# A change to a kernel

A Trainium2 kernel in Tile for eight cores. Each change is traced through the code before it is run; then its result is given, and at the end why.

## The inputs

From the reference program:

~~~python
D_MODEL = 1024
BATCH = 1
SEQ = 2048
DEPTH = 1
GRID_W = 64
CTX_LEN = 256
N_MIXERS = 3
N_ATTN_LAYERS = len(range(0, DEPTH, N_MIXERS))
N_LRU_LAYERS = len(range(1, DEPTH, N_MIXERS))
N_CONV_LAYERS = len(range(2, DEPTH, N_MIXERS))
HEAD_DIM = 64
N_HEADS = D_MODEL // HEAD_DIM
N_KV_HEADS = 4
GROUP = N_HEADS // N_KV_HEADS
WINDOW = 128
BLOCK = 128
ROPE_BASE = 10000.0
D_RNN = D_MODEL
LRU_BLOCK_W = 256
N_LRU_BLOCKS = D_RNN // LRU_BLOCK_W
LRU_CONV_W = 4
LRU_CONV_PAD = (LRU_CONV_W // 2, LRU_CONV_W - 1 - LRU_CONV_W // 2)
LRU_C = 8.0
CONV_K = 31
CONV_PAD = (CONV_K // 2, CONV_K // 2)
N_EXPERTS = 16
D_FF_EXPERT = 2 * D_MODEL
EC_CAPACITY_FACTOR = 2
DEEPNORM_ALPHA = (2 * DEPTH) ** 0.25
DEEPNORM_BETA = (8 * DEPTH) ** -0.25
LN_EPS = 1e-5
NEG_INF = -1e30
kernel_name = "hybrid_interleaved_diffusion_trunk"
~~~

The reference program's inputs, by name, type and shape, before any split over the cores:

~~~text
x: bfloat16 [1, 2048, 1024]
c: bfloat16 [1, 1024]
ctx: bfloat16 [1, 256, 1024]
c_ctx: bfloat16 [1024]
ada_w: bfloat16 [1, 1024, 6144]
ada_b: bfloat16 [1, 6144]
ln1_g: bfloat16 [1, 1024]
ln1_b: bfloat16 [1, 1024]
ln2_g: bfloat16 [1, 1024]
ln2_b: bfloat16 [1, 1024]
attn_w_qkv: bfloat16 [1, 1024, 1536]
attn_sink: bfloat16 [1, 16]
attn_w_o: bfloat16 [1, 1024, 1024]
lru_w_in: bfloat16 [0, 1024, 2048]
lru_conv_w: bfloat16 [0, 4, 1024]
lru_conv_b: bfloat16 [0, 1024]
lru_gate_a_w: bfloat16 [0, 2, 4, 256, 256]
lru_gate_a_b: bfloat16 [0, 2, 1024]
lru_gate_x_w: bfloat16 [0, 2, 4, 256, 256]
lru_gate_x_b: bfloat16 [0, 2, 1024]
lru_lambda: bfloat16 [0, 2, 1024]
lru_w_out: bfloat16 [0, 1024, 1024]
conv_w_in: bfloat16 [0, 1024, 2048]
conv_b_in: bfloat16 [0, 2048]
conv_dw_w: bfloat16 [0, 31, 1024]
conv_dw_b: bfloat16 [0, 1024]
conv_ln_g: bfloat16 [0, 1024]
conv_ln_b: bfloat16 [0, 1024]
conv_w_out: bfloat16 [0, 1024, 1024]
conv_b_out: bfloat16 [0, 1024]
moe_router: bfloat16 [1, 1024, 16]
moe_w1: bfloat16 [1, 16, 1024, 2048]
moe_w3: bfloat16 [1, 16, 1024, 2048]
moe_w2: bfloat16 [1, 16, 2048, 1024]
~~~

## The kernel

This version passes the check below.

~~~python
import contextlib
import numpy as np
import concourse.bass as bass
from concourse import mybir
from concourse.replica_groups import get_cc_xor_peer_info
BF = mybir.dt.bfloat16
F32 = mybir.dt.float32
U32 = mybir.dt.uint32
I32 = mybir.dt.int32
ALU = mybir.AluOpType
ACT = mybir.ActivationFunctionType
AX = mybir.AxisListType
ET = mybir.EngineType
ALL = [list(range(8))]
MESH = ("core_a", "core_b", "hbm")
ALPHA = 2.0 ** 0.25
EPS = 1e-5
CAP = 256
NREF = 4
WD = 960
PIECES = [(0, 512), (512, 768), (768, 1024)]
def input_shard_spec():
    return {
        "moe_w1": (None, MESH, None, None),
        "moe_w3": (None, MESH, None, None),
        "moe_w2": (None, MESH, None, None),
    }
def _bf(a):
    import ml_dtypes
    return np.ascontiguousarray(a.astype(ml_dtypes.bfloat16))
def _rope_table():
    n = np.arange(2048)
    inv = 10000.0 ** (-np.arange(16, dtype=np.float64) / 16)
    ang = np.concatenate([(n // 64)[:, None] * inv, (n % 64)[:, None] * inv], axis=-1)
    c, s = np.cos(ang), np.sin(ang)
    return np.concatenate([c, c, -s, s], axis=-1).astype(np.float32)
def _mask_table():
    m = np.zeros((16, 128, 640), np.float32)
    q = np.arange(128)[:, None]
    k = np.arange(128)[None, :]
    for b in range(16):
        m[b, :, 256:384] = np.where((k >= q) & (b > 0), 0, -1e30)
        m[b, :, 512:640] = np.where((k <= q) & (b < 15), 0, -1e30)
    return _bf(m.reshape(2048, 640))
def _consts_bf():
    p = np.arange(128)
    ident = np.eye(128)
    ones = np.ones((128, 128))
    tri = (p[:, None] <= p[None, :]).astype(np.float32)
    iota = np.broadcast_to(p, (128, 128))
    blk = (p[:, None] // 64 == p[None, :] // 64).astype(np.float32)
    e6 = (p[:, None] // 3 == p[None, :] // 64).astype(np.float32)
    pcol = np.broadcast_to(p[:, None], (128, 32))
    gcol = np.broadcast_to(np.arange(16)[None, :, None], (128, 16, 2)).reshape(128, 32)
    return _bf(np.concatenate([ident, ones, tri, iota, blk, e6, pcol, gcol], axis=1))
def _consts_f32():
    p = np.arange(128)
    j = p % 64
    thr0 = np.where(j == 0, 0.0, 2.0 ** (j - 64.0))
    sel2 = np.stack([p == 0, p == 64], axis=1)
    return np.ascontiguousarray(
        np.concatenate([np.ones((128, 128)), sel2, j[:, None], thr0[:, None]], axis=1).astype(np.float32)
    )
def kernel(tc, ins, outs):
    nc = tc.nc
    out = outs[0]
    V, S, G, PE = nc.vector, nc.scalar, nc.gpsimd, nc.tensor
    pid = nc.sync.partition_id()
    off_prev = (pid * 256 + 1920) % 2048
    off_own = pid * 256
    off_next = (pid * 256 + 256) % 2048
    d_rope = nc.inline_tensor(_rope_table(), name="c_rope")
    d_mask = nc.inline_tensor(_mask_table(), name="c_mask")
    d_cb = nc.inline_tensor(_consts_bf(), name="c_bf")
    d_cf = nc.inline_tensor(_consts_f32(), name="c_f32")
    x = ins["x"][0]
    ctx = ins["ctx"][0]
    def order(later, earlier):
        tc.add_manual_dep(
            later.ins, earlier.ins.name,
            mybir.DependencyInfo(mybir.DependencyClass.NoSync, mybir.DependencyReason.DATA), reason="order",
        )
    with (
        tc.tile_pool(name="keep", bufs=1) as keep,
        tc.tile_pool(name="wts", bufs=6) as wpool,
        tc.tile_pool(name="dr", bufs=1, space=bass.MemoryType.DRAM) as dram,
    ):
        cb = keep.tile([128, 832], BF, name="cb")
        cf = keep.tile([128, 132], F32, name="cf")
        ident, ones, tri, iota, blk = (cb[:, i * 128:(i + 1) * 128] for i in range(5))
        e6 = cb[0:6, 640:768]
        agd = dram.tile([2048, 1024], BF, name="agd")
        dense = [dram.tile([2048, b_ - a_], BF, name="dense%d" % i) for i, (a_, b_) in enumerate(PIECES)]
        rows_d = dram.tile([4, 8, 128], F32, name="rows_d")
        rr1 = keep.tile([128, 2, 1024], F32, name="rr1")
        mvk = keep.tile([128, 2, 2], F32, name="mvk")
        rsk = keep.tile([128, 2], F32, name="rsk")
        g2r = keep.tile([128, 1024], F32, name="g2r")
        l1g = keep.tile([128, 1024], BF, name="l1g")
        l1b = keep.tile([128, 1024], BF, name="l1b")
        l2g = keep.tile([128, 1024], BF, name="l2g")
        l2b = keep.tile([128, 1024], BF, name="l2b")
        x2 = keep.tile([128, 2, 1024], BF, name="x2")
        aff = keep.tile([128, 8, 2, 2], F32, name="aff")
        a48 = keep.tile([128, 2, 16, 3], BF, name="a48")
        ares = keep.tile([128, 2, 2, 16], F32, name="ares")
        hb = keep.tile([48, 2, 128], BF, name="hb")
        rt = keep.tile([128, 8, 16], BF, name="rt")
        zt = keep.tile([128, 512], BF, name="zt")
        pw = keep.tile([128, 1], F32, name="pw")
        def load_expert(e):
            lst = {}
            last = None
            for c in range(4):
                for nm in ("moe_w1", "moe_w3"):
                    t = wpool.tile([128, 8, 512], BF, name="wt", tag="wt")
                    nc.sync.dma_start(
                        out=t[:], in_=ins[nm][0, e, :, c * 512:(c + 1) * 512].rearrange("(k p) f -> p k f", p=128)
                    )
                    lst[nm, c] = t
            for c in range(4):
                t = wpool.tile([128, 4, 1024], BF, name="wt", tag="wt")
                last = nc.sync.dma_start(
                    out=t[:], in_=ins["moe_w2"][0, e, c * 512:(c + 1) * 512, :].rearrange("(k p) d -> p k d", p=128)
                )
                lst["moe_w2", c] = t
            return lst, last
        with (
            tc.tile_pool(name="att", bufs=1) as at,
            tc.tile_pool(name="attw", bufs=2) as aw,
            tc.tile_pool(name="psS", bufs=2, space=bass.MemoryType.PSUM) as psS,
            tc.tile_pool(name="psP", bufs=2, space=bass.MemoryType.PSUM) as psP,
            tc.tile_pool(name="psO", bufs=2, space=bass.MemoryType.PSUM) as psO,
            contextlib.ExitStack() as es_,
        ):
            ea = es_.enter_context(tc.tile_pool(name="early", bufs=1))
            ew = es_.enter_context(tc.tile_pool(name="earlyw", bufs=2))
            adv = ins["ada_w"][0].rearrange("(k p) (j r f) -> p k j r f", p=128, j=6, r=8)
            crow = ea.tile([18, 128], BF, name="crow")
            nc.scalar.dma_start(out=crow[0:8, :], in_=ins["c"][0].rearrange("(k p) -> k p", p=128))
            nc.scalar.dma_start(out=crow[8:16, :], in_=ins["c_ctx"].rearrange("(k p) -> k p", p=128))
            adab = ins["ada_b"][0].rearrange("(j r f) -> j r f", j=6, r=8)
            adaw1 = ea.tile([128, 8, 2, 128], BF, name="adaw1")
            for j in range(2):
                nc.sync.dma_start(out=adaw1[:, :, j, :], in_=ins["ada_w"][0][:, bass.ds(pid * 128 + j * 1024, 128)].rearrange("(k p) f -> p k f", p=128))
            nc.scalar.dma_start(out=cb[:], in_=d_cb[:, :])
            nc.sync.dma_start(out=crow[16:18, :], in_=ins["ada_b"][0].rearrange("(j f) -> j f", j=6)[0:2, bass.ds(pid * 128, 128)])
            xt = at.tile([128, 2, 1024], BF, name="xt")
            xc = wpool.tile([128, 4, 1024], BF, name="wt", tag="wt")
            xtiles = [xc[:, 0, :], xc[:, 1, :], xc[:, 2, :], xt[:, 0, :], xt[:, 1, :], xc[:, 3, :]]
            nc.sync.dma_start(out=xt[:], in_=x[bass.ds(off_own, 256), :].rearrange("(a p) d -> p a d", p=128))
            nc.scalar.dma_start(out=xc[:, 0:2, :], in_=ctx.rearrange("(a p) d -> p a d", p=128))
            nc.sync.dma_start(out=xc[:, 2, :], in_=x[bass.ds(off_prev, 128), :])
            nc.sync.dma_start(out=xc[:, 3, :], in_=x[bass.ds(off_next, 128), :])
            wqt = [wpool.tile([128, 8, 512], BF, name="wt", tag="wt") for _ in range(3)]
            wqs = ins["attn_w_qkv"][0].rearrange("(k p) f -> p k f", p=128)
            nc.sync.dma_start(out=wqt[2][:], in_=wqs[:, :, 1024:1536])
            rope = ea.tile([128, 4, 128], F32, name="rope")
            nc.sync.dma_start(out=rope[:, 0, :], in_=d_rope[bass.ds(off_prev, 128), :])
            nc.sync.dma_start(out=rope[:, 1:3, :], in_=d_rope[bass.ds(off_own, 256), :].rearrange("(a p) d -> p a d", p=128))
            nc.sync.dma_start(out=rope[:, 3, :], in_=d_rope[bass.ds(off_next, 128), :])
            for h in range(2):
                nc.sync.dma_start(out=wqt[h][:], in_=wqs[:, :, h * 512:(h + 1) * 512])
            mask = at.tile([128, 2, 640], BF, name="mask")
            nc.sync.dma_start(out=mask[:], in_=d_mask[bass.ds(off_own, 256), :].rearrange("(a p) d -> p a d", p=128))
            sinkb = at.tile([128, 16], BF, name="sinkb")
            nc.sync.dma_start(out=sinkb[:], in_=ins["attn_sink"][0:1, :].to_broadcast([128, 16]))
            adaw2 = wpool.tile([128, 8, 4, 128], BF, name="wt", tag="wt")
            for j in range(4):
                nc.sync.dma_start(out=adaw2[:, :, j, :], in_=ins["ada_w"][0][:, bass.ds(pid * 128 + (j + 2) * 1024, 128)].rearrange("(k p) f -> p k f", p=128))
            brow = ea.tile([1, 4, 128], BF, name="brow")
            nc.sync.dma_start(out=brow[:], in_=ins["ada_b"][0:1, :].rearrange("o (j f) -> o j f", j=6)[:, 2:6, bass.ds(pid * 128, 128)])
            wo = at.tile([128, 8, 1024], BF, name="wo")
            nc.sync.dma_start(out=wo[:], in_=ins["attn_w_o"][0].rearrange("(k p) f -> p k f", p=128))
            for nm, t in (("ln1_g", l1g), ("ln1_b", l1b), ("ln2_g", l2g), ("ln2_b", l2b)):
                nc.sync.dma_start(out=t[:], in_=ins[nm][0:1, :].to_broadcast([128, 1024]))
            nc.sync.dma_start(out=rt[:], in_=ins["moe_router"][0].rearrange("(k p) e -> p k e", p=128))
            nc.sync.dma_start(out=cf[:], in_=d_cf[:, :])
            G.memset(zt[:], 0.0)
            G.memset(pw[:], -0.5)
            qz = at.tile([128, 2, 16, 128], BF, name="qz")
            G.memset(qz[:], 0.0)
            modA = keep.tile([128, 8, 2, 2], F32, name="modA")
            cps = psO.tile([128, 18], BF, name="cps", tag="op")
            PE.transpose(cps[:], crow[:], ident[0:18, 0:18])
            ccol = ea.tile([128, 18], F32, name="ccol")
            V.tensor_copy(ccol[:], cps[:])
            th = ea.tile([128, 16], F32, name="th")
            S.activation(th[:], ccol[:, 0:16], ACT.Tanh, scale=0.5)
            V.tensor_scalar(th[:], th[:], 0.5, 0.5, op0=ALU.mult, op1=ALU.add)
            scol = ea.tile([128, 2, 8], BF, name="scol")
            V.tensor_mul(scol[:].rearrange("p c k -> p (c k)"), th[:], ccol[:, 0:16])
            mps = psO.tile([128, 2, 2], F32, name="mps", tag="op")
            for j in range(2):
                for k in range(8):
                    PE.matmul(mps[:, j, :], adaw1[:, k, j, :], scol[:, :, k], start=k == 0, stop=k == 7)
            mym = ea.tile([128, 2, 2], F32, name="mym")
            V.tensor_tensor(mym[:], mps[:], ccol[:, 16:18].unsqueeze(2).to_broadcast([128, 2, 2]), op=ALU.add)
            V.tensor_scalar(mym[:, 1, :], mym[:, 1, :], 1.0, None, op0=ALU.add)
            with tc.collective(replica_groups=ALL, shared_outs=[modA[:]], sems=1) as cc:
                (r,) = cc.sems
                cc.remote_dma_broadcast_einops(modA[:], mym[:], remote_sem=r, repeat="R p m c -> S p R m c")
                cc.wait_inc(r, 16, acquire=[modA[:]])
            uT = ea.tile([128, 8, 768], BF, name="uT")
            for k in range(8):
                tp = psP.tile([128, 768], BF, name="tp", tag="pt")
                for t in (3, 4, 0, 1, 2, 5):
                    PE.transpose(tp[:, t * 128:(t + 1) * 128], xtiles[t][:, k * 128:(k + 1) * 128], ident)
                if k % 2 == 0:
                    S.activation(uT[:, k, 256:768], tp[:, 256:768], ACT.Identity, bias=modA[:, k, 0, 0:1], scale=modA[:, k, 1, 0:1])
                    S.activation(uT[:, k, 0:256], tp[:, 0:256], ACT.Identity, bias=modA[:, k, 0, 1:2], scale=modA[:, k, 1, 1:2])
                else:
                    V.tensor_scalar(uT[:, k, 256:768], tp[:, 256:768], modA[:, k, 1, 0:1], modA[:, k, 0, 0:1], op0=ALU.mult, op1=ALU.add)
                    V.tensor_scalar(uT[:, k, 0:256], tp[:, 0:256], modA[:, k, 1, 1:2], modA[:, k, 0, 1:2], op0=ALU.mult, op1=ALU.add)
            vt = at.tile([128, 6, 256], BF, name="vt")
            kT = at.tile([128, 2, 768], BF, name="kT")
            def rope_mul(ps3, cosb, s1, s2, nsh):
                ta = ew.tile([128, *nsh, 64], F32, name="ropa", tag="ropa")
                tb = ew.tile([128, *nsh, 64], F32, name="ropb", tag="ropb")
                V.tensor_tensor(ta[:], ps3, cosb, op=ALU.mult)
                V.tensor_tensor(tb[..., 0:32], ps3[..., 32:64], s1, op=ALU.mult)
                V.tensor_tensor(tb[..., 32:64], ps3[..., 0:32], s2, op=ALU.mult)
                return ta, tb
            for tp_ in range(3):
                kv = psS.tile([128, 2, 512], F32, name="kv", tag="sp")
                for i in range(2):
                    t = tp_ * 2 + i
                    for k in range(8):
                        PE.matmul(kv[:, i, :], uT[:, k, t * 128:(t + 1) * 128], wqt[2][:, k, :], start=k == 0, stop=k == 7)
                S.copy(vt[:, tp_ * 2:tp_ * 2 + 2, :], kv[:, :, 256:512])
                kr = ew.tile([128, 2, 4, 64], BF, name="kr", tag="kr")
                if tp_ == 0:
                    S.copy(kr[:].rearrange("p i g d -> p i (g d)"), kv[:, :, 0:256])
                else:
                    rt0 = tp_ * 2 - 2
                    for i in range(2):
                        k3 = kv[:, i, 0:256].rearrange("p (g d) -> p g d", g=4)
                        ta, tb = rope_mul(
                            k3,
                            rope[:, rt0 + i, 0:64].unsqueeze(1).to_broadcast([128, 4, 64]),
                            rope[:, rt0 + i, 64:96].unsqueeze(1).to_broadcast([128, 4, 32]),
                            rope[:, rt0 + i, 96:128].unsqueeze(1).to_broadcast([128, 4, 32]),
                            (4,),
                        )
                        G.tensor_tensor(kr[:, i], ta[:], tb[:], op=ALU.add)
                kp = psP.tile([128, 2, 2, 128], BF, name="kp", tag="pt")
                for i in range(2):
                    for gp in range(2):
                        PE.transpose(kp[:, gp, i, :], kr[:, i, 2 * gp:2 * gp + 2, :].rearrange("p g d -> p (g d)"), ident)
                V.tensor_copy(kT[:, :, tp_ * 256:tp_ * 256 + 256], kp[:].rearrange("p g i t -> p g (i t)"))
            for b in range(2):
                qp = psS.tile([128, 1024], F32, name="qp", tag="sp")
                for h in range(2):
                    for k in range(8):
                        PE.matmul(qp[:, h * 512:(h + 1) * 512], uT[:, k, 384 + b * 128:512 + b * 128], wqt[h][:, k, :], start=k == 0, stop=k == 7)
                    q3 = qp[:, h * 512:(h + 1) * 512].rearrange("p (g d) -> p g d", g=8)
                    ta, tb = rope_mul(
                        q3,
                        rope[:, 1 + b, 0:64].unsqueeze(1).to_broadcast([128, 8, 64]),
                        rope[:, 1 + b, 64:96].unsqueeze(1).to_broadcast([128, 8, 32]),
                        rope[:, 1 + b, 96:128].unsqueeze(1).to_broadcast([128, 8, 32]),
                        (8,),
                    )
                    qr = ew.tile([128, 4, 2, 64], BF, name="qr", tag="qr")
                    eng = V if h == 0 else G
                    eng.tensor_tensor(
                        qr[:].rearrange("p i s d -> p s i d"),
                        ta[:].rearrange("p (s i) d -> p s i d", s=2),
                        tb[:].rearrange("p (s i) d -> p s i d", s=2),
                        op=ALU.add,
                    )
                    tq = psP.tile([128, 4, 128], BF, name="tq", tag="pt")
                    for i in range(4):
                        PE.transpose(tq[:, i, :], qr[:, i].rearrange("p s d -> p (s d)"), ident)
                    V.tensor_copy(qz[0:64, b, h * 8:h * 8 + 4, :], tq[0:64])
                    S.copy(qz[64:128, b, h * 8 + 4:h * 8 + 8, :], tq[64:128])
            rp = psO.tile([1, 512], F32, name="rp", tag="op")
            for k in range(8):
                PE.matmul(rp[:], scol[:, 0, k:k + 1], adaw2[:, k].rearrange("p j f -> p (j f)"), start=k == 0, stop=k == 7)
            mrow = ea.tile([1, 4, 128], F32, name="mrow")
            V.tensor_tensor(mrow[:], rp[:].rearrange("p (j f) -> p j f", j=4), brow[:], op=ALU.add)
            V.tensor_scalar(mrow[:, 2, :], mrow[:, 2, :], 1.0, None, op0=ALU.add)
            with tc.collective(replica_groups=ALL, shared_outs=[rows_d[:]], sems=1) as cc:
                (r,) = cc.sems
                cc.remote_dma_broadcast_einops(rows_d[:], mrow[:], remote_sem=r, repeat="R o j f -> S j (R o) f")
                cc.wait_inc(r, 16, acquire=[rows_d[:]])
            g1r = at.tile([128, 1024], F32, name="g1r")
            A2 = at.tile([128, 1024], F32, name="A2")
            B2 = at.tile([128, 1024], F32, name="B2")
            for j, t in ((0, g1r), (2, A2), (1, B2), (3, g2r)):
                nc.sync.dma_start(out=t[:], in_=rows_d[j:j + 1].rearrange("j r f -> j (r f)").to_broadcast([128, 1024]))
            es_.close()
            G.tensor_tensor(rr1[:, 0, :], l1b[:], A2[:], op=ALU.mult)
            G.tensor_tensor(B2[:], B2[:], rr1[:, 0, :], op=ALU.add)
            G.tensor_tensor(A2[:], l1g[:], A2[:], op=ALU.mult)
            nsink = at.tile([128, 16], F32, name="nsink")
            G.tensor_scalar(nsink[:], sinkb[:], -1.0, None, op0=ALU.mult)
            wA, last_dma = load_expert(0)
            for i, (a_, b_) in enumerate(PIECES):
                dv = dense[i][:].rearrange("(n p) w -> p n w", p=128)
                for n in range(0, 16, 4):
                    nc.sync.dma_start(out=dv[:, n:n + 4, :], in_=zt[:, 0:b_ - a_].unsqueeze(1).to_broadcast([128, 4, b_ - a_]))
            for b in range(2):
                nm = aw.tile([128, 16], F32, name="nm", tag="nm")
                rs = aw.tile([128, 16], F32, name="rs", tag="rs")
                ob = aw.tile([128, 16, 64], BF, name="ob", tag="ob")
                oT = aw.tile([128, 8, 128], BF, name="oT", tag="oT")
                for hg in range(2):
                    op = psO.tile([128, 8, 64], F32, name="op", tag="op")
                    for hh in range(8):
                        h = hg * 8 + hh
                        g = h // 4
                        sp = psS.tile([128, 1024], F32, name="sp", tag="sp")
                        lq = qz[:, b, h, :]
                        PE.matmul(sp[:, 256:512], lq, kT[:, g // 2, 0:256], start=True, stop=True)
                        PE.matmul(sp[:, 512:896], lq, kT[:, g // 2, 256 + b * 128:640 + b * 128], start=True, stop=True)
                        sm = aw.tile([128, 640], F32, name="sm", tag="sm")
                        V.tensor_tensor_reduce(
                            out=sm[:], in0=sp[:, 256:896], in1=mask[:, b, :], scale=-0.125, scalar=nsink[:, h:h + 1],
                            op0=ALU.add, op1=ALU.min, accum_out=nm[:, h:h + 1],
                        )
                        p = aw.tile([128, 640], BF, name="p", tag="p")
                        S.activation(p[:], sm[:], ACT.Exp, bias=nm[:, h:h + 1], scale=-1.0, accum_out=rs[:, h:h + 1])
                        pt = psP.tile([128, 5, 128], BF, name="pt", tag="pt")
                        for j in range(5):
                            PE.transpose(pt[:, j, :], p[:, j * 128:(j + 1) * 128], ident)
                        pT = aw.tile([128, 5, 128], BF, name="pT", tag="pT")
                        if h % 2 == 0:
                            V.tensor_copy(pT[:], pt[:])
                        else:
                            S.copy(pT[:], pt[:])
                        for j in range(5):
                            vi = j if j < 2 else j + b
                            PE.matmul(op[:, hh, :], pT[:, j, :], vt[:, vi, g * 64:(g + 1) * 64], start=j == 0, stop=j == 4)
                    hs = slice(hg * 8, hg * 8 + 8)
                    es = aw.tile([128, 8], F32, name="es", tag="es")
                    V.tensor_tensor(es[:], nm[:, hs], nsink[:, hs], op=ALU.subtract)
                    S.activation(es[:], es[:], ACT.Exp)
                    V.tensor_tensor(es[:], es[:], rs[:, hs], op=ALU.add)
                    V.reciprocal(es[:], es[:])
                    V.tensor_tensor(ob[:, hs, :], op[:], es[:].unsqueeze(2).to_broadcast([128, 8, 64]), op=ALU.mult)
                    tq = psP.tile([128, 4, 128], BF, name="tq", tag="pt")
                    for j in range(4):
                        PE.transpose(tq[:, j, :], ob[:, hg * 8 + 2 * j:hg * 8 + 2 * j + 2, :].rearrange("p a d -> p (a d)"), ident)
                    S.copy(oT[:, hg * 4:hg * 4 + 4, :], tq[:])
                st = aw.tile([128, 2, 6], F32, name="st", tag="st")
                rb = rr1[:, b, :]
                for n in range(2):
                    sl = slice(n * 512, (n + 1) * 512)
                    yp = psO.tile([128, 512], F32, name="yp", tag="op")
                    for k in range(8):
                        PE.matmul(yp[:], oT[:, k, :], wo[:, k, sl], start=k == 0, stop=k == 7)
                    t = aw.tile([128, 512], F32, name="t", tag="t")
                    V.tensor_tensor(t[:], yp[:], g1r[:, sl], op=ALU.mult)
                    V.scalar_tensor_tensor(rb[:, sl], xt[:, b, sl], ALPHA, t[:], op0=ALU.mult, op1=ALU.add)
                    V.bn_stats(st[:, n, :], rb[:, sl])
                mv, rstd = mvk[:, b, :], rsk[:, b:b + 1]
                V.bn_aggr(mv, st[:].rearrange("p a b -> p (a b)"))
                ve = aw.tile([128, 1], F32, name="ve", tag="ve")
                V.tensor_scalar(ve[:], mv[:, 1:2], EPS, None, op0=ALU.add)
                G.tensor_tensor(rstd, ve[:], pw[:], op=ALU.pow)
                lp = psO.tile([128, 16], F32, name="lp", tag="op")
                x2T = aw.tile([128, 8, 128], BF, name="x2T", tag="x2T")
                for n in range(2):
                    sl = slice(n * 512, (n + 1) * 512)
                    t2 = aw.tile([128, 512], F32, name="t2", tag="t")
                    V.scalar_tensor_tensor(t2[:], rb[:, sl], mv[:, 0:1], A2[:, sl], op0=ALU.subtract, op1=ALU.mult)
                    V.scalar_tensor_tensor(x2[:, b, sl], t2[:], rstd, B2[:, sl], op0=ALU.mult, op1=ALU.add)
                    xp = psP.tile([128, 4, 128], BF, name="xp", tag="pt")
                    for k in range(4):
                        PE.transpose(xp[:, k, :], x2[:, b, n * 512 + k * 128:n * 512 + (k + 1) * 128], ident)
                    S.copy(x2T[:, n * 4:n * 4 + 4, :], xp[:])
                    for k in range(n * 4, n * 4 + 4):
                        PE.matmul(lp[:], x2T[:, k, :], rt[:, k, :], start=k == 0, stop=k == 7)
                lm = aw.tile([128, 1], F32, name="lm", tag="lm")
                V.tensor_reduce(lm[:], lp[:], AX.X, ALU.max, negate=True)
                ls = aw.tile([128, 1], F32, name="ls", tag="ls")
                ex = aw.tile([128, 16], F32, name="ex", tag="ex")
                S.activation(ex[:], lp[:], ACT.Exp, bias=lm[:], accum_out=ls[:])
                V.reciprocal(ls[:], ls[:])
                af = aw.tile([128, 16], F32, name="af", tag="af")
                V.tensor_scalar(af[:], ex[:], ls[:], None, op0=ALU.mult)
                V.tensor_copy(a48[:, b, :, 0], af[:])
                V.tensor_tensor(ares[:, b, 0], af[:], a48[:, b, :, 0], op=ALU.subtract)
                V.tensor_copy(a48[:, b, :, 1], ares[:, b, 0])
                V.tensor_tensor(a48[:, b, :, 2], ares[:, b, 0], a48[:, b, :, 1], op=ALU.subtract)
                S.copy(aff[:, :, b, :], af[:].rearrange("p (s e) -> p s e", e=2))
                hp_ = psO.tile([48, 128], BF, name="hp_", tag="op")
                PE.transpose(hp_[:], a48[:, b].rearrange("p e c -> p (e c)"), ident)
                V.tensor_copy(hb[:, b, :], hp_[:])
        with tc.tile_pool(name="moe", bufs=1) as mo, tc.tile_pool(name="moew", bufs=2) as mw:
            vals = mo.tile([128, 16, 2], F32, name="vals")
            hv = mo.tile([6, 8, 256], BF, name="hv")
            vv = vals[:].rearrange("p (r a) e -> p r (a e)", r=8)
            with tc.collective(replica_groups=ALL, shared_outs=[vals[:], hv[:], agd[:]], sems=3) as cc:
                s0, s1, s2 = cc.sems
                cc.remote_dma_broadcast_einops(hv[:], hb[:].rearrange("q b t -> q (b t)"), remote_sem=s0, rearrange="R (S q) t -> S q R t")
                cc.remote_dma_broadcast_einops(vv, aff[:].rearrange("p s a e -> p s (a e)"), remote_sem=s1, rearrange="R p S f -> S p R f")
                cc.remote_dma_broadcast_einops(agd[:], x2[:], remote_sem=s2, repeat="R p a d -> S (R a p) d", sizes={"a": 2, "p": 128})
                cc.wait_inc(s0, 16, acquire=[hv[:]])
                cc.wait_inc(s1, 16, acquire=[vals[:]])
                cc.wait_inc(s2, 16, acquire=[agd[:]])
            wB, _ = load_expert(1)
            idx = mo.tile([128, 2, 2], U32, name="idx")
            gate = mo.tile([128, 2, 2], F32, name="gate")
            onesf, sel2, jcol, thr0 = cf[:, 0:128], cf[:, 128:130], cf[:, 130:131], cf[:, 131:132]
            with tc.tile_pool(name="psV", bufs=1, space=bass.MemoryType.PSUM) as psV, tc.tile_pool(
                name="psT", bufs=1, space=bass.MemoryType.PSUM
            ) as psT:
                vb = psV.tile([128, 2048], F32, name="vb")
                hvf = hv[:].rearrange("q r t -> q (r t)")
                for i in range(4):
                    PE.matmul(vb[:, i * 512:(i + 1) * 512], e6, hvf[:, i * 512:(i + 1) * 512], start=True, stop=True)
                jd = mo.tile([128, WD], BF, name="jd")
                ja = mo.tile([128, 2048 - WD], BF, name="ja")
                NA = 2048 - WD
                def count(thr):
                    cd = mw.tile([128, 1], F32, name="cd", tag="cd")
                    ca = mw.tile([128, 1], F32, name="ca", tag="ca")
                    V.tensor_scalar(jd[:], vb[:, 0:WD], thr, 0.0, op0=ALU.is_ge, op1=ALU.add, accum_out=cd[:])
                    S.activation(ja[:], vb[:, WD:2048], ACT.Sign, bias=thr, scale=-1.0, accum_out=ca[:])
                    v = mw.tile([128, 1], F32, name="v", tag="v")
                    V.scalar_tensor_tensor(v[:], ca[:], -0.5, cd[:], op0=ALU.mult, op1=ALU.add)
                    ind = mw.tile([128, 1], BF, name="ind", tag="ind")
                    V.tensor_scalar(ind[:], v[:], CAP - 0.75 - NA / 2.0, None, op0=ALU.is_ge)
                    n = psT.tile([128, 1], F32, name="n", tag="n")
                    PE.matmul(n[:], blk, ind[:], start=True, stop=True)
                    return n
                n = count(thr0)
                lo = mo.tile([128, 1], F32, name="lo")
                lw = mo.tile([128, 1], F32, name="lw")
                wk = mo.tile([128, NREF], F32, name="wk")
                jw = mo.tile([128, NREF], F32, name="jw")
                lbits = mo.tile([128, 1], I32, name="lbits")
                V.tensor_scalar(lbits[:], n[:], 62.0, 8388608.0, op0=ALU.add, op1=ALU.mult)
                lof = lbits[:].bitcast(F32)
                thr = mw.tile([128, 1], F32, name="thr", tag="thr")
                for s in range(NREF):
                    V.tensor_scalar(wk[:, s:s + 1], lof, 64.0 ** -(s + 1), None, op0=ALU.mult)
                    V.tensor_tensor(jw[:, s:s + 1], wk[:, s:s + 1], jcol, op=ALU.mult)
                    if s == 0:
                        V.scalar_tensor_tensor(lo[:], n[:], 1.5, lof, op0=ALU.is_ge, op1=ALU.mult)
                        V.tensor_tensor(thr[:], lo[:], jw[:, 0:1], op=ALU.add)
                for s in range(NREF):
                    V.tensor_tensor(lw[:], lo[:], wk[:, s:s + 1], op=ALU.subtract)
                    if s + 1 < NREF:
                        base = mw.tile([128, 1], F32, name="base", tag="base")
                        V.tensor_tensor(base[:], lw[:], jw[:, s + 1:s + 2], op=ALU.add)
                    n = count(thr[:])
                    if s + 1 < NREF:
                        thr = mw.tile([128, 1], F32, name="thr", tag="thr")
                        V.scalar_tensor_tensor(thr[:], n[:], wk[:, s:s + 1], base[:], op0=ALU.mult, op1=ALU.add)
                    V.scalar_tensor_tensor(lo[:], n[:], wk[:, s:s + 1], lw[:], op0=ALU.mult, op1=ALU.add)
                l2_ = mo.tile([128, 2], F32, name="l2_")
                V.tensor_scalar(l2_[:], sel2, lo[:], None, op0=ALU.mult)
                lp2 = psT.tile([128, 2], F32, name="lp2", tag="n")
                PE.matmul(lp2[:], onesf, l2_[:], start=True, stop=True)
                sel = mo.tile([128, 16, 2], BF, name="sel")
                V.tensor_tensor(sel[:], vals[:], lp2[:].unsqueeze(1).to_broadcast([128, 16, 2]), op=ALU.is_ge)
                pp = psT.tile([128, 2, 32], F32, name="pp", tag="pp")
                self_ = sel[:].rearrange("p g e -> p (g e)")
                PE.matmul(pp[:, 1, :], ones, self_, start=True, stop=True)
                PE.matmul(pp[:, 0, :], tri, self_, start=True, stop=True)
                tot = mo.tile([128, 16, 2], F32, name="tot")
                V.tensor_copy(tot[:].rearrange("p g e -> p (g e)"), pp[:, 1, :])
                cum = mo.tile([128, 16, 2], F32, name="cum")
                for e in range(2):
                    V.tensor_tensor_scan(cum[:, :, e], cf[:, 0:16], tot[:, :, e], 0.0, op0=ALU.mult, op1=ALU.add)
                V.tensor_tensor(cum[:], cum[:], tot[:], op=ALU.subtract)
                pos = mo.tile([128, 16, 2], F32, name="pos")
                posf = pos[:].rearrange("p g e -> p (g e)")
                V.tensor_tensor(posf, pp[:, 0, :], cum[:].rearrange("p g e -> p (g e)"), op=ALU.add)
                V.tensor_tensor(pos[:], pos[:], sel[:], op=ALU.mult)
                hm = mo.tile([128, 16, 2, 2], F32, name="hm")
                V.tensor_scalar(hm[:, :, :, 1], pos[:], 128.5, None, op0=ALU.is_ge)
                V.tensor_scalar(hm[:, :, :, 0], pos[:], 128.5, None, op0=ALU.is_lt)
                V.scalar_tensor_tensor(pos[:], hm[:, :, :, 1], -128.0, pos[:], op0=ALU.mult, op1=ALU.add)
                V.tensor_scalar(posf, posf, -1.0, None, op0=ALU.add)
                info = mo.tile([128, 16, 2, 5], BF, name="info")
                inf2 = mo.tile([128, 16, 2, 2, 5], BF, name="inf2")
                res = mo.tile([128, 2, 16, 2], F32, name="res")
                G.tensor_copy(info[:, :, :, 0], cb[:, 768:800].rearrange("p (g e) -> p g e", e=2))
                G.tensor_copy(info[:, :, :, 1], cb[:, 800:832].rearrange("p (g e) -> p g e", e=2))
                G.tensor_copy(info[:, :, :, 2], vals[:])
                G.tensor_tensor(res[:, 0], vals[:], info[:, :, :, 2], op=ALU.subtract)
                G.tensor_copy(info[:, :, :, 3], res[:, 0])
                G.tensor_tensor(info[:, :, :, 4], res[:, 0], info[:, :, :, 3], op=ALU.subtract)
                V.tensor_tensor(
                    inf2[:].rearrange("p g e h c -> p (g e) h c"),
                    info[:].rearrange("p g e c -> p (g e) c").unsqueeze(2).to_broadcast([128, 32, 2, 5]),
                    hm[:].rearrange("p g e h -> p (g e) h").unsqueeze(3).to_broadcast([128, 32, 2, 5]),
                    op=ALU.mult,
                )
                for e in range(2):
                    ip = psT.tile([128, 2, 5], F32, name="ip", tag="ip")
                    oh = mo.tile([128, 16, 128], BF, name="oh%d" % e)
                    for g in range(16):
                        (V if e == 0 else G).tensor_scalar(oh[:, g, :], iota, pos[:, g, e:e + 1], None, op0=ALU.is_equal)
                    for g in range(16):
                        PE.matmul(ip[:].rearrange("p h c -> p (h c)"), oh[:, g, :], inf2[:, g, e].rearrange("p h c -> p (h c)"), start=g == 0, stop=g == 15)
                    ipc = mo.tile([128, 2, 5], F32, name="ipc%d" % e)
                    V.tensor_copy(ipc[:], ip[:])
                    V.scalar_tensor_tensor(idx[:, e, :], ipc[:, :, 1], 128.0, ipc[:, :, 0], op0=ALU.mult, op1=ALU.add)
                    V.tensor_tensor(gate[:, e, :], ipc[:, :, 2], ipc[:, :, 3], op=ALU.add)
                    V.tensor_tensor(gate[:, e, :], gate[:, e, :], ipc[:, :, 4], op=ALU.add)
            with (
                tc.tile_pool(name="psH", bufs=2, space=bass.MemoryType.PSUM) as psH,
                tc.tile_pool(name="psX", bufs=2, space=bass.MemoryType.PSUM) as psX,
                tc.tile_pool(name="psY", bufs=2, space=bass.MemoryType.PSUM) as psY,
            ):
                comb = [mo.tile([128, 8, 2, b_ - a_], BF, name="comb%d" % i) for i, (a_, b_) in enumerate(PIECES)]
                xgTs = []
                for e in range(2):
                    xgT = mo.tile([128, 8, 256], BF, name="xgT%d" % e)
                    for hf in range(2):
                        xg = mw.tile([128, 1024], BF, name="xg", tag="xg")
                        G.indirect_dma_start(
                            out=xg[:], out_offset=None, in_=agd[:],
                            in_offset=bass.IndirectOffsetOnAxis(ap=idx[:, e, hf:hf + 1], axis=0),
                        )
                        xp = psX.tile([128, 8, 128], BF, name="xp", tag="xp")
                        for k in range(8):
                            PE.transpose(xp[:, k, :], xg[:, k * 128:(k + 1) * 128], ident)
                        V.tensor_copy(xgT[:, :, hf * 128:(hf + 1) * 128], xp[:])
                    xgTs.append(xgT)
                for e in range(2):
                    w = (wA, wB)[e]
                    xgT = xgTs[e]
                    hid = mo.tile([128, 16, 256], BF, name="hid%d" % e)
                    for f in range(16):
                        c, fo = f // 4, (f % 4) * 128
                        hp = psH.tile([128, 2, 256], F32, name="hp", tag="hp")
                        for i, nm_ in enumerate(("moe_w1", "moe_w3")):
                            for k in range(8):
                                PE.matmul(hp[:, i, :], w[nm_, c][:, k, fo:fo + 128], xgT[:, k, :], start=k == 0, stop=k == 7)
                        sl_ = mw.tile([128, 256], F32, name="sl_", tag="sl_")
                        S.activation(sl_[:], hp[:, 0, :], ACT.Silu)
                        hm_i = V.tensor_tensor(hid[:, f, :], hp[:, 1, :], sl_[:], op=ALU.mult)
                        if e == 0 and f in (2, 3):
                            b = f - 2
                            i1 = V.tensor_scalar(rr1[:, b, :], rr1[:, b, :], mvk[:, b, 0:1], rsk[:, b:b + 1], op0=ALU.subtract, op1=ALU.mult)
                            order(i1, hm_i)
                            V.scalar_tensor_tensor(rr1[:, b, :], rr1[:, b, :], ALPHA, l1g[:], op0=ALU.mult, op1=ALU.mult)
                            V.scalar_tensor_tensor(rr1[:, b, :], l1b[:], ALPHA, rr1[:, b, :], op0=ALU.mult, op1=ALU.add)
                    yt = mo.tile([128, 2, 1024], BF, name="yt%d" % e)
                    for i, (a_, b_) in enumerate(PIECES):
                        W = b_ - a_
                        for a in range(2):
                            yp = psY.tile([128, 512], F32, name="yp", tag="yp")
                            for f in range(16):
                                PE.matmul(yp[:, 0:W], hid[:, f, a * 128:(a + 1) * 128], w["moe_w2", f // 4][:, f % 4, a_:b_], start=f == 0, stop=f == 15)
                            V.scalar_tensor_tensor(yt[:, a, a_:b_], yp[:, 0:W], gate[:, e, a:a + 1], g2r[:, a_:b_], op0=ALU.mult, op1=ALU.mult)
                            kw = dict(compute_op=ALU.add) if e else {}
                            G.indirect_dma_start(
                                out=dense[i][:], out_offset=bass.IndirectOffsetOnAxis(ap=idx[:, e, a:a + 1], axis=0),
                                in_=yt[:, a, a_:b_], in_offset=None, **kw,
                            )
                        if e == 1:
                            with tc.collective(replica_groups=ALL, shared_outs=[comb[i][:]], sems=1) as cc:
                                (r,) = cc.sems
                                cc.remote_dma_broadcast_einops(comb[i][:], dense[i][:], remote_sem=r, rearrange="R (S a p) d -> S p R a d", sizes={"a": 2, "p": 128})
                                cc.wait_inc(r, 16, acquire=[comb[i][:]])
                rr = [rr1[:, a, :] for a in range(2)]
                st = [mo.tile([128, len(PIECES), 6], F32, name="st%d" % a) for a in range(2)]
                xo = [mo.tile([128, 1024], BF, name="xo%d" % a) for a in range(2)]
                full = [mo.tile([128, 8, 1024], BF, name="full%d" % a) for a in range(2)]
                for i, (a_, b_) in enumerate(PIECES):
                    W = b_ - a_
                    for a in range(2):
                        fp = psY.tile([128, 512], F32, name="fp", tag="yp")
                        for k in range(8):
                            PE.matmul(fp[:, 0:W], ident, comb[i][:, k, a, :], start=k == 0, stop=k == 7)
                        V.tensor_tensor(rr[a][:, a_:b_], fp[:, 0:W], rr1[:, a, a_:b_], op=ALU.add)
                        V.bn_stats(st[a][:, i, :], rr[a][:, a_:b_])
                for a in range(2):
                    mv = mo.tile([128, 2], F32, name="mv2%d" % a)
                    V.bn_aggr(mv[:], st[a][:].rearrange("p a b -> p (a b)"))
                    rstd = mo.tile([128, 1], F32, name="rstd2%d" % a)
                    V.tensor_scalar(rstd[:], mv[:, 1:2], EPS, None, op0=ALU.add)
                    G.tensor_tensor(rstd[:], rstd[:], pw[:], op=ALU.pow)
                    V.scalar_tensor_tensor(rr[a], rr[a], mv[:, 0:1], l2g[:], op0=ALU.subtract, op1=ALU.mult)
                    V.scalar_tensor_tensor(xo[a][:], rr[a], rstd[:], l2b[:], op0=ALU.mult, op1=ALU.add)
                ov = out[0].rearrange("(r a p) d -> p r a d", p=128, a=2)
                with tc.collective(replica_groups=ALL, shared_outs=[full[0][:], full[1][:]], sems=2) as cc:
                    for arm in tc.SwitchCoreId([ET.Pool, ET.SP], n=128):
                        r = arm.logical % 8
                        if r == 0:
                            cc.wait_entry_barrier(synchronizes=[full[0][:], full[1][:]])
                            tot_ = sum(bin(get_cc_xor_peer_info(arm.logical + k, k).peer_dma_mask).count("1") for k in range(1, 8))
                            for a in range(2):
                                nc.sync.dma_start(out=ov[:, 0, a, :], in_=xo[a][:])
                                cc.wait_inc(cc.sems[a], tot_, acquire=[full[a][:]])
                                nc.sync.dma_start(out=ov[:, 1:8, a, :], in_=full[a][:, 1:8, :])
                        else:
                            p = get_cc_xor_peer_info(arm.logical, r)
                            for a in range(2):
                                cc.remote_dma(
                                    full[a][:, r, :], xo[a][:], remote_sem=cc.sems[a],
                                    pid=p.peer_pid, routing_id=p.peer_routing_id, dma_engine_mask=p.peer_dma_mask,
                                )
~~~

## The check

Each version is built for the chip and then run in the instruction-level simulator with its race detector on. The run must end, and the outputs must be finite and agree with the reference within bounds. A version can fail by a data race, a semaphore race, a deadlock, NaN or inf, wrong values, a read of memory that it has not written, or a refusal by the build. The simulator fills memory that was never written with NaN and refuses most reads of bytes that still belong to an earlier tile. Tile gives a tile its slot at its first write; tiles of one tag take their slots in the order in which the code first writes them, while other ready work may be reordered; a deadlock over slots is found when the kernel is built.

## Change 1, to the kernel above

~~~diff
--- before.py
+++ after.py
@@ -17,8 +17,8 @@
 EPS = 1e-5
 CAP = 256
 NREF = 4
-WD = 960
-PIECES = [(0, 512), (512, 768), (768, 1024)]
+WD = 1024
+PIECES = [(0, 256), (256, 512), (512, 768), (768, 1024)]
 def input_shard_spec():
     return {
         "moe_w1": (None, MESH, None, None),
@@ -106,7 +106,7 @@
         ares = keep.tile([128, 2, 2, 16], F32, name="ares")
         hb = keep.tile([48, 2, 128], BF, name="hb")
         rt = keep.tile([128, 8, 16], BF, name="rt")
-        zt = keep.tile([128, 512], BF, name="zt")
+        zt = keep.tile([128, 256], BF, name="zt")
         pw = keep.tile([128, 1], F32, name="pw")
         def load_expert(e):
             lst = {}
@@ -407,18 +407,19 @@
             with tc.tile_pool(name="psV", bufs=1, space=bass.MemoryType.PSUM) as psV, tc.tile_pool(
                 name="psT", bufs=1, space=bass.MemoryType.PSUM
             ) as psT:
-                vb = psV.tile([128, 2048], F32, name="vb")
+                vbd = psV.tile([128, 1024], F32, name="vbd")
+                vba = psV.tile([128, 1024], F32, name="vba")
                 hvf = hv[:].rearrange("q r t -> q (r t)")
                 for i in range(4):
-                    PE.matmul(vb[:, i * 512:(i + 1) * 512], e6, hvf[:, i * 512:(i + 1) * 512], start=True, stop=True)
+                    PE.matmul((vbd, vba)[i // 2][:, (i % 2) * 512:(i % 2) * 512 + 512], e6, hvf[:, i * 512:(i + 1) * 512], start=True, stop=True)
                 jd = mo.tile([128, WD], BF, name="jd")
                 ja = mo.tile([128, 2048 - WD], BF, name="ja")
                 NA = 2048 - WD
                 def count(thr):
                     cd = mw.tile([128, 1], F32, name="cd", tag="cd")
                     ca = mw.tile([128, 1], F32, name="ca", tag="ca")
-                    V.tensor_scalar(jd[:], vb[:, 0:WD], thr, 0.0, op0=ALU.is_ge, op1=ALU.add, accum_out=cd[:])
-                    S.activation(ja[:], vb[:, WD:2048], ACT.Sign, bias=thr, scale=-1.0, accum_out=ca[:])
+                    V.tensor_scalar(jd[:], vbd[:], thr, 0.0, op0=ALU.is_ge, op1=ALU.add, accum_out=cd[:])
+                    S.activation(ja[:], vba[:], ACT.Sign, bias=thr, scale=-1.0, accum_out=ca[:])
                     v = mw.tile([128, 1], F32, name="v", tag="v")
                     V.scalar_tensor_tensor(v[:], ca[:], -0.5, cd[:], op0=ALU.mult, op1=ALU.add)
                     ind = mw.tile([128, 1], BF, name="ind", tag="ind")
@@ -495,7 +496,7 @@
                     ip = psT.tile([128, 2, 5], F32, name="ip", tag="ip")
                     oh = mo.tile([128, 16, 128], BF, name="oh%d" % e)
                     for g in range(16):
-                        (V if e == 0 else G).tensor_scalar(oh[:, g, :], iota, pos[:, g, e:e + 1], None, op0=ALU.is_equal)
+                        V.tensor_scalar(oh[:, g, :], iota, pos[:, g, e:e + 1], None, op0=ALU.is_equal)
                     for g in range(16):
                         PE.matmul(ip[:].rearrange("p h c -> p (h c)"), oh[:, g, :], inf2[:, g, e].rearrange("p h c -> p (h c)"), start=g == 0, stop=g == 15)
                     ipc = mo.tile([128, 2, 5], F32, name="ipc%d" % e)
@@ -551,10 +552,13 @@
                                 PE.matmul(yp[:, 0:W], hid[:, f, a * 128:(a + 1) * 128], w["moe_w2", f // 4][:, f % 4, a_:b_], start=f == 0, stop=f == 15)
                             V.scalar_tensor_tensor(yt[:, a, a_:b_], yp[:, 0:W], gate[:, e, a:a + 1], g2r[:, a_:b_], op0=ALU.mult, op1=ALU.mult)
                             kw = dict(compute_op=ALU.add) if e else {}
-                            G.indirect_dma_start(
+                            sc = G.indirect_dma_start(
                                 out=dense[i][:], out_offset=bass.IndirectOffsetOnAxis(ap=idx[:, e, a:a + 1], axis=0),
                                 in_=yt[:, a, a_:b_], in_offset=None, **kw,
                             )
+                            if a == 1:
+                                tc.declare_no_dep(sc.ins, sc0.ins, reason="the two halves of one expert hold distinct tokens")
+                            sc0 = sc
                         if e == 1:
                             with tc.collective(replica_groups=ALL, shared_outs=[comb[i][:]], sems=1) as cc:
                                 (r,) = cc.sems
@@ -572,16 +576,16 @@
                             PE.matmul(fp[:, 0:W], ident, comb[i][:, k, a, :], start=k == 0, stop=k == 7)
                         V.tensor_tensor(rr[a][:, a_:b_], fp[:, 0:W], rr1[:, a, a_:b_], op=ALU.add)
                         V.bn_stats(st[a][:, i, :], rr[a][:, a_:b_])
-                for a in range(2):
-                    mv = mo.tile([128, 2], F32, name="mv2%d" % a)
-                    V.bn_aggr(mv[:], st[a][:].rearrange("p a b -> p (a b)"))
-                    rstd = mo.tile([128, 1], F32, name="rstd2%d" % a)
-                    V.tensor_scalar(rstd[:], mv[:, 1:2], EPS, None, op0=ALU.add)
-                    G.tensor_tensor(rstd[:], rstd[:], pw[:], op=ALU.pow)
-                    V.scalar_tensor_tensor(rr[a], rr[a], mv[:, 0:1], l2g[:], op0=ALU.subtract, op1=ALU.mult)
-                    V.scalar_tensor_tensor(xo[a][:], rr[a], rstd[:], l2b[:], op0=ALU.mult, op1=ALU.add)
+                        if i + 1 == len(PIECES):
+                            mv = mo.tile([128, 2], F32, name="mv2%d" % a)
+                            V.bn_aggr(mv[:], st[a][:].rearrange("p a b -> p (a b)"))
+                            rstd = mo.tile([128, 1], F32, name="rstd2%d" % a)
+                            V.tensor_scalar(rstd[:], mv[:, 1:2], EPS, None, op0=ALU.add)
+                            G.tensor_tensor(rstd[:], rstd[:], pw[:], op=ALU.pow)
+                            V.scalar_tensor_tensor(rr[a], rr[a], mv[:, 0:1], l2g[:], op0=ALU.subtract, op1=ALU.mult)
+                            V.scalar_tensor_tensor(xo[a][:], rr[a], rstd[:], l2b[:], op0=ALU.mult, op1=ALU.add)
                 ov = out[0].rearrange("(r a p) d -> p r a d", p=128, a=2)
-                with tc.collective(replica_groups=ALL, shared_outs=[full[0][:], full[1][:]], sems=2) as cc:
+                with tc.collective(replica_groups=ALL, shared_outs=[full[0][:], full[1][:]], sems=4) as cc:
                     for arm in tc.SwitchCoreId([ET.Pool, ET.SP], n=128):
                         r = arm.logical % 8
                         if r == 0:
@@ -589,12 +593,16 @@
                             tot_ = sum(bin(get_cc_xor_peer_info(arm.logical + k, k).peer_dma_mask).count("1") for k in range(1, 8))
                             for a in range(2):
                                 nc.sync.dma_start(out=ov[:, 0, a, :], in_=xo[a][:])
-                                cc.wait_inc(cc.sems[a], tot_, acquire=[full[a][:]])
-                                nc.sync.dma_start(out=ov[:, 1:8, a, :], in_=full[a][:, 1:8, :])
+                                for q in range(2):
+                                    ps_ = slice(q * 64, q * 64 + 64)
+                                    cc.wait_inc(cc.sems[a * 2 + q], tot_, acquire=[full[a][ps_]])
+                                    nc.sync.dma_start(out=ov[ps_, 1:8, a, :], in_=full[a][ps_, 1:8, :])
                         else:
                             p = get_cc_xor_peer_info(arm.logical, r)
                             for a in range(2):
-                                cc.remote_dma(
-                                    full[a][:, r, :], xo[a][:], remote_sem=cc.sems[a],
-                                    pid=p.peer_pid, routing_id=p.peer_routing_id, dma_engine_mask=p.peer_dma_mask,
-                                )
+                                for q in range(2):
+                                    ps_ = slice(q * 64, q * 64 + 64)
+                                    cc.remote_dma(
+                                        full[a][ps_, r, :], xo[a][ps_, :], remote_sem=cc.sems[a * 2 + q],
+                                        pid=p.peer_pid, routing_id=p.peer_routing_id, dma_engine_mask=p.peer_dma_mask,
+                                    )
~~~

### Trace

1. The hunks in order.
- Constants: `WD` 960 to 1024; `PIECES` becomes four pieces of 256, which resizes `dense`, `comb`, `st` and the loops over pieces.
- `zt` goes from [128, 512] to [128, 256] BF.
- `vb` is split into `vbd` and `vba`, each [128, 1024] F32 in `psV`; `count` reads one on V and the other on S.
- `oh` for e = 1 moves from G to V.
- The scatters into `dense[i]`: a = 1 is declared independent of a = 0 through `sc0`.
- The final normalisation moves into the piece loop, under `if i + 1 == len(PIECES)`.
- The last collective: `sems=4`, with transfers and waits split into partition halves 0:64 and 64:128.

2. Pieces. `dense[0..3]` are each [2048, 256], which covers columns 0:256, 256:512, 512:768 and 768:1024 once each. The zero fill reads `zt[:, 0:b_ - a_]`; at i = 0 that is `zt[:, 0:256]`, the whole tile. For n = 0, 4, 8, 12 it writes four row blocks, so all 16 are filled. `G.memset(zt[:], 0.0)` still writes the source. Does any reader want 512 columns of `zt`? The only use is that fill, and every W is now 256.

3. `comb` space per partition: before, 8·2·(512+256+256)·2 = 32768 bytes; now 4·8·2·256·2 = 32768. `st[a]` grows from 72 to 96 bytes, `jd` by 128 and `ja` falls by 128, while `zt` gives back 512. SBUF has no new pressure worth adding up.

4. PSUM in the search. `vbd` is 4096 bytes, two 2 KiB banks, and `vba` another two; the old `vb` took four. `psT` has tags n, pp and ip, three banks. The total is seven of eight. Matmul i = 0 goes to `vbd[:, 0:512]`, i = 1 to `vbd[:, 512:1024]`, i = 2 and 3 to `vba` likewise. Each output fills exactly one bank. V and S read different banks, so the collision rule on the Trainium skill's page "PSUM — Partial Sum Buffer" is not touched. Before, bank 1 of `vb` held both column 959 and column 960.

5. Does `count` stay right with the new split? cd is the number of first-half values at or above thr. `ACT.Sign` with scale -1 and bias thr sums (below) minus (above) over 1024 values. v = cd + 0.5·(above − below), and adding NA/2 = 512 gives cd + above, plus one half for an equal value. The test is v ≥ 256 − 0.75 − 512, with `NA = 2048 - WD` = 1024. That is a total of at least 255.25; one tie counts 255.5 and passes, as intended. `jd` is [128, 1024] and `ja` [128, 1024], matching both input widths.

6. `oh` on V: `iota` is BF in SBUF, `pos[:, g, e:e + 1]` is an F32 [128, 1] scalar, output BF in SBUF. V already runs this exact form at e = 0. `oh0` and `oh1` remain separate tiles.

7. Scatters. For i = 0, e = 0, a = 0, `sc0` is set; at a = 1 `declare_no_dep(sc.ins, sc0.ins)` names the scatter just before, of the same piece and expert. No trip reads `sc0` unset. Can two rows coincide? `pos` numbers selected tokens 1, 2, ...; `hm` sends 1..128 to half 0 and 129.. to half 1, and the one-hot against iota 0..127 gives at most one token per slot. A 257th token gets value 128 and matches nothing. Could a slot stay empty, with idx 0 and a duplicate row 0? The kept `lo` is taken to have a counted total of at least 255.25, and four refinements by 64 narrow the bracket to fp32 scale, so 256 slots would fill; `sel` then uses is_ge on the same values.

8. If 256 slots fill, the two halves write disjoint rows, and for e = 1 the accumulates read and write disjoint rows. The warning on the DMA page about an accumulate beside another access concerns the same bytes; each row here is 256·2 = 512 bytes of its own, which is not below the stated 512-byte limit for read-modify-write.

9. Is anything else left unordered by the dropped edge? The e = 0 scatters need the zero fill: a = 0 waits for it on G, and a = 1 is issued from G later with that wait already passed. The e = 1 scatters need both e = 0 scatters, and the broadcast needs both e = 1 scatters. Only the pair (a = 1, a = 0) is named; no printed line drops the edges to later accesses. If the history kept only the last overlapping writer, the a = 0 scatter could be missed, a data race; how the history is stored is not in the printed lines, and tracking is described as by access history. This is the main residual risk.

10. Normalisation in the loop. At i = 3, a = 0, `st[0][:, 0..3, :]` have all been written, the last by `V.bn_stats` just above. `bn_aggr` takes 24 values, four groups of 256. `rr[0]` is then scaled in place; `rr1[:, 1, 768:1024]`, read next, is a different slice. `mv2%d` and `rstd2%d` are allocated once per a, since the condition holds only at i = 3. `yp` slots rotate as before.

11. Final gather. Core 0 waits on `cc.sems[a * 2 + q]`: indices 0, 1, 2, 3. Sender r issues four transfers, one per (a, q), on the same index. Each semaphore thus gets one transfer from each of seven senders, and `tot_` sums the popcounts of seven masks. Does a 64-partition transfer still raise the count by its mask's popcount? The mask argument is unchanged, and 64 still divides by up to 16 engines, so a count by engines agrees. No semaphore is shared between halves, so no partial count can be met by another transfer.

12. Shapes: `full[a][ps_, r, :]` and `xo[a][ps_, :]` are [64, 1024], starting at partition 0 or 64. The output DMA uses [64, 7, 1024] on both sides. `acquire=[full[a][ps_]]` covers precisely the rows read next, and the four waits together cover both `shared_outs`. `wait_entry_barrier` still names both tiles. Slot 0 of `full` is never read.

13. The fourth `comb` collective repeats the same order on every core, broadcast then wait, and each reads its own `dense[i]`; no cyclic wait appears.

14. Weighing: no certain fault was found. The riskiest new access is the unordered second scatter into `dense[i]`, closed only if the one-hot positions give each half distinct rows; ordering towards later readers rests on untouched edges. The forecast is a pass, with a data race at the scatters as the next most likely result.

Verdict before the run: it passes the check (chance of passing: 77 in 100).

### Result

The version failed with a data race.

~~~text
concourse.bass_interp.WorkerRaceCondition: Worker process crashed during simulation: 3 (exit code 1), 5 (exit code 1)
Worker 3 raised bass_rust.RaceCondition: Single-core race (core 2)
WRITE(dense0_107) without proper synchronization with prior op WRITE(dense0_107) that updates DMASW4_88 to 16, but this WRITE only waited on DMASW4_88 >= 0. Both are SDMA packets (numbered per (queue, engine) ring, over the whole run, in the order their producers registered them): prior is packet #4 on SWDGE queue 0 (qPoolDynamic) engine 0; current is packet #5 on SWDGE queue 0 (qPoolDynamic) engine 15: different SDMA engines of one queue, and nothing but a waited semaphore orders packets across engines. Remedy: wait the earlier DMA's semaphore before issuing the later one, or keep every packe [cut]
Prior Instruction I-2096 :  PL DMACopy wait:S[DVE_88]>=272 out=[dt.bfloat16@dense0_107_set:[[256, 2048], [1, 256]]] in=[dt.bfloat16@yt0_2075_set:[[2048, 128], [1, 256]], dt.uint32@idx_1461_set:[[4, 128], [1, 1]], R[Pool_last_index_2094]] queue=qPoolDynamic mode=Copy oob_is_err=True cce_op=AluOpType.bypass single_packet=False ant_dge_precooked=False  update:S[DMASW4_88]+=16 layer=timed_kernel
Current Instruction I-2117 :  PL DMACopy wait:S[DVE_88]>=273 out=[dt.bfloat16@dense0_107_set:[[256, 2048], [1, 256]]] in=[dt.bfloat16@yt0_2075_set+1024:[[2048, 128], [1, 256]], dt.uint32@idx_1461_set+1:[[4, 128], [1, 1]], R[Pool_last_index_2115]] queue=qPoolDynamic mode=Copy oob_is_err=True cce_op=AluOpType.bypass single_packet=False ant_dge_precooked=False  update:S[DMASW5_88]+=16 layer=timed_kernel
Prior Instruction Traceback:
File "kernel.py", line 555, in tile_own_
~~~

## Trying a fix

On core 2 the prior I-2096 reads `yt0` and `idx` at offset 0 and updates DMASW4_88. The current I-2117 reads `yt0` at +1024 and `idx` at +1 and updates DMASW5_88. Both have bypass, so they are the e = 0, i = 0 scatters of a = 0 and a = 1. The current one waits only for DVE_88 >= 273, its `yt` half, and for DMASW4_88 >= 0, which is nothing. Both outputs are described as all 2048 rows of `dense0`, and engines 0 and 15 are unordered. The added `tc.declare_no_dep(sc.ins, sc0.ins, ...)` removed the edge, in every piece and for the e = 1 accumulates too. The repair is to restore that semaphore wait; dropping the declaration does so for all eight pairs. The remedy text is cut.

~~~diff
--- before.py
+++ after.py
@@ -553,11 +553,8 @@
                             V.scalar_tensor_tensor(yt[:, a, a_:b_], yp[:, 0:W], gate[:, e, a:a + 1], g2r[:, a_:b_], op0=ALU.mult, op1=ALU.mult)
                             kw = dict(compute_op=ALU.add) if e else {}
-                            sc = G.indirect_dma_start(
+                            G.indirect_dma_start(
                                 out=dense[i][:], out_offset=bass.IndirectOffsetOnAxis(ap=idx[:, e, a:a + 1], axis=0),
                                 in_=yt[:, a, a_:b_], in_offset=None, **kw,
                             )
-                            if a == 1:
-                                tc.declare_no_dep(sc.ins, sc0.ins, reason="the two halves of one expert hold distinct tokens")
-                            sc0 = sc
                         if e == 1:
                             with tc.collective(replica_groups=ALL, shared_outs=[comb[i][:]], sems=1) as cc:
~~~

With the declaration gone, the tracked write-after-write on `dense[i]` makes the a = 1 scatter wait for the a = 0 count of 16, as in the passing kernel, and chains the e = 1 accumulates as well. No tile, slot or count is added. What the first fault could still hide is the last collective, with four semaphores and 64-partition transfers: `tot_` must hold for each half, and partial acquires must cover the reads. That leaves a modest risk. Chance of passing: 86 in 100.

The patched version passed the check.

The run confirms that restoring the tracked order between the scatters cures the reported race and that the final collective's halves pass; the patched version was not run on a chip. The patch gives up the overlap of the two scatters in all eight pairs. The other hunks passed only together.

## Why change 1 failed

Only a waited semaphore orders packets across engines, as the message states and the Trainium skill's page "DMA: Bandwidth & Descriptors" agrees. Before the change, Tile's write-after-write edge on `dense[i]` supplied that wait.

On a chip, harm would need two rows in common. Slots 1 to 128 go to half 0 and later ones to half 1, so full halves name distinct tokens; an empty slot has idx 0 and names row 0.

The trace in hindsight. Step 7 found the declaration and step 8 closed it with "the two halves write disjoint rows". It was assumed that 256 slots fill. Nothing printed before the run said so: the rows come from `idx` in memory. Step 9 then looked for the race at later accesses of `dense[i]`, and step 14 named the scatters as the riskiest access but gave the disjoint rows as the closing line.

Step 7's reason for full slots leaves out a step: 255 tokens and one tie counted as half make 255.5, and is_ge takes the tie whole, so at a counted threshold with a total of at least 255.25 it takes at least 256.

To carry over. Where a change drops the dependency between two indirect DMA writes into one tensor, check what still makes the second wait on the first's semaphore, and whether the run-time indices of the two can name the same row, an empty slot with idx 0 included.
